# A change to a kernel

A Trainium2 kernel in raw Bass. Each change is traced through the code before it is run; then its result is given, and at the end why.

## The inputs

From the reference program:

~~~python
D_MODEL = 2048
BATCH = 1
SEQ = 256
DEPTH = 1
CHUNK = 64
D_MIX = D_MODEL
D_LRU = D_MIX // 2
D_POOL = D_MIX - D_LRU
LRU_HEADS = 16
LRU_HEAD_DIM = D_LRU // LRU_HEADS
CONV_WIDTH = 4
LRU_C = 8.0
POOL_WINDOWS = (2, 4, 8, 16)
POOL_GROUPS = len(POOL_WINDOWS)
POOL_GROUP_DIM = D_POOL // POOL_GROUPS
D_FF = ((8 * D_MODEL + 3 * 256 - 1) // (3 * 256)) * 256
N_MOD = 6
EPS = 1e-6
N_HEADS_MLA = 8
Q_LORA_RANK = 512
KV_LORA_RANK = 512
QK_NOPE_DIM = 128
QK_ROPE_DIM = 64
QK_HEAD_DIM = QK_NOPE_DIM + QK_ROPE_DIM
V_HEAD_DIM = 128
MLA_WIDTH = N_HEADS_MLA * V_HEAD_DIM
N_HEADS_SB = 8
SB_HEAD_DIM = 128
SB_WIDTH = N_HEADS_SB * SB_HEAD_DIM
D_FF_2 = -(-8 * D_MODEL // (3 * 256)) * 256
D_IN = Q_LORA_RANK + KV_LORA_RANK + QK_ROPE_DIM + 3 * SB_WIDTH + 2 * D_MODEL
Q_BLOCK = 128
ROPE_THETA = 10000.0
_drawn_inputs = setup_inputs
def setup_inputs(seed=0):
    out = dict(first_inputs(seed))
    for name, value in second_inputs(seed + 1).items():
        if name != "x":
            out[name + "_2"] = value
    return out
def setup_inputs(seed=0):
    import zlib
    import numpy as np
    out = dict(_drawn_inputs(seed))
    spreads = {}
    factors = {'g_norm_mix': 3.612,
     'b_conv': 4.468,
     'b_rg_a': 8.0,
     'b_rg_i': 8.0,
     'ls_pool': 2.705,
     'g_norm_ffn': 3.661,
     'g_norm1_2': 7.178,
     'g_norm2_2': 4.204,
     'g_q_latent_2': 8.0,
     'g_kv_latent_2': 8.0,
     'g_q_head_2': 8.0,
     'g_k_head_2': 8.0}
    for name, (base, spread) in spreads.items():
        noise = np.random.default_rng([zlib.crc32(name.encode()), seed]).standard_normal(out[name].shape)
        drawn = base * np.exp(spread * noise) if base else spread * noise
        out[name] = __import__('jax').numpy.asarray(drawn.astype(out[name].dtype))
    for name, factor in factors.items():
        out[name] = (out[name] * factor).astype(out[name].dtype)
    return out
~~~

## The kernel

This version passes the check below. Parts that the changes do not touch are left out, as marked.

~~~python
import numpy as np
from contextlib import ExitStack
import concourse.bass as bass
from concourse import mybir
F32 = mybir.dt.float32
F32R = mybir.dt.float32r
I32 = mybir.dt.int32
ALU = mybir.AluOpType
ACT = mybir.ActivationFunctionType
AX_X = mybir.AxisListType.X
T = 256
D = 2048
P = 128
KT = D // P
D_FF = 5632
LRU = 1024
HEADS = 8
EPS = 1e-6
COLS = 512
# ... lines 20 to 25 left out
COL = {}
# ... lines 27 to 38 left out
LAT = [("A", 8), ("B", 12), ("C", 16), ("A", 0), ("B", 4), ("A", 20), ("B", 24)]
# ... lines 40 to 42 left out
MERGED = (2, 3, 0, 1)
Q_WIN1, Q_LAT, Q_PROJ_B, Q_PROJ_A, Q_WOUT2 = 0, 4, 6, 8, 10
NATIVE = ((0, 24), (2 * U_WOUT1, 2 * U_FFN1))
def native_before(s):
    return sum(max(0, min(s, last) - first) for first, last in NATIVE)
ADA_OUT, ADA_2 = 4 * 16 + 40, 10 * 16
def ada_slot(at):
    if at < 4 * 16:
        return at % 8
    if at < ADA_OUT or at >= ADA_2:
        return at % 4
# ... lines 54 to 60 stand in the diff
          (3, 2), (3, 3), (3, 0), (3, 1)]
W_OUT1_PAIR = "BACB"
PIECES = [(0, 0), (1, 0), (0, 1), (1, 1), (2, 0), (2, 1), (3, 0), (3, 1)]
DOWN_LAST = [(0, 0), (0, 1), (1, 0), (1, 1), (0, 2), (1, 2), (0, 3), (1, 3)]
RING3 = ((2 * U_FFN1, 2 * U_WIN2 + 30), (2 * U_WOUT2 + 8, 2 * N_UNITS))
def ring(s):
    if s < 26:
        return s % 2, s
    for first, last in RING3:
        if first <= s < last:
# ... lines 71 to 76 left out
        self.at, self.start, self.per, self.turn = 0, 0, 0, None
# ... lines 78 to 81 left out
        self.at, self.per = self.start + self.per * turns, 0
    def value(self, more=0, times=1, over=1):
        n = (self.at + more) // over * times
        if not self.per:
            return n
        assert self.per % over == 0
        return self.turn * (self.per // over * times) + n
# ... lines 89 to 91 left out
        self.A, self.B, self.C = Count(), Count(), Count()
        self.ada, self.ada_group = Count(), Count()
        self.gate, self.hid = Count(), Count()
        self.quad, self.chain = Count(), Count()
# ... lines 96 to 110 left out
def build(nc, x, c_rows, positions, rows_src, weights, ada_w, base_const, att_const, rg_a, rg_i, w_pool, out):
    w_in, w_out, w_gate, w_up, w_down, w_in2, w_uq, w_ukv, w_pa, w_pb, w_out2, w_ffin2, w_ffout2 = weights
    with ExitStack() as ctx:
# ... lines 114 to 130 left out
        X = place("X", [P, 2, D])
# ... lines 132 to 144 left out
        PRM = place("PRM", [P, BLOCKS * P])
        MOD = place("MOD", [P, 192])
        BASE = place("BASE", [P, N_BASE])
        CA = place("CA", [P, 32])
        MC = place("MC", [P, 16])
        SM = place("SM", [P, 64])
# ... lines 151 to 154 left out
        yt = yf.rearrange("p (a b) -> p a b", a=2)
        ident, ones = BASE[:, IDENT:IDENT + P], BASE[:, ONES:ONES + P]
        tiles = lambda a, n: rf[:, a * T:(a + n) * T]
        ADA = [tiles(64 + 4 * i, 4) for i in range(4)] + [tiles(n, 4) for n in (4, 8, 12, 40)]
# ... lines 159 to 177 left out
        XT = [quad_of(16 + 4 * q) for q in range(4)]
        XP = [tiles(16 + 4 * n, 4).rearrange("p (a b) -> p a b", a=2) for n in range(2)]
        x_hat_of = lambda k: tiles(0, 16).rearrange("p (a b) -> p a b", a=2) if k == 1 else yt
# ... lines 181 to 191 left out
        RS1, TOTAL = SM[:, 48:50], SM[:, 56:58]
# ... lines 193 to 199 left out
        gf_row = next(src for block_at, r, n, c0, c1, src in rows_src if (block_at * P + r, n) == (gf_at, KT))\
            .rearrange("(o r) n -> o (r n)", o=1)
        sem = lambda n: ctx.enter_context(nc.semaphore(n))
        raw_in = [sem(f"raw_in{i}") for i in range(4)]
# ... lines 204 to 213 stand in the diff
            sem(n) for n in ("mix_w", "base_in", "c_in", "con_in", "pos_in", "rows_in", "x_rows"))
        c_t, prm_t, prm_ready, praw_zero, cact = (
            sem(n) for n in ("c_t", "prm_t", "prm_ready", "praw_zero", "cact"))
        sq_ready, ms_ready, rt_ready = (sem(n) for n in ("sq_ready", "ms_ready", "rt_ready"))
        x_step, x_gained, gf_in = sem("x_step"), sem("x_gained"), sem("gf_in")
        row_mm, row_ev, row_out, gt_row = sem("row_mm"), sem("row_ev"), sem("row_out"), sem("gt_row")
        gate_done, up_done, hid_t, hid_hi, hid_lo = (
            sem(n) for n in ("gate_done", "up_done", "hid_t", "hid_hi", "hid_lo"))
        conv_step, lam_done, c8_done, rg_mm, rg_sig, a_done, tanh_done, gelu_done, m2_done, root_done = (
            sem(n) for n in ("conv_step", "lam_done", "c8_done", "rg_mm", "rg_sig", "a_done", "tanh_done",
                             "gelu_done", "m2_done", "root_done"))
        conv_first, ix_done = sem("conv_first"), sem("ix_done")
        bands, pooled_mm, pooled, pool_mm, pool_ev = (
            sem(n) for n in ("bands", "pooled_mm", "pooled", "pool_mm", "pool_ev"))
        lat_sq, lat_ss, lat_ms, lat_rt, lat_ev, ang_done, trig_done = (
            sem(n) for n in ("lat_sq", "lat_ss", "lat_ms", "lat_rt", "lat_ev", "ang_done", "trig_done"))
        z_mm, z_dve, z_act, sp_done, u_mm, w_dve, a_act, y_mm, y_ev = (
            sem(n) for n in ("z_mm", "z_dve", "z_act", "sp_done", "u_mm", "w_dve", "a_act", "y_mm", "y_ev"))
        hd_sq, hd_ss, hd_ms, hd_rt, rope_in, rope_swap, hd_scaled = (
            sem(n) for n in ("hd_sq", "hd_ss", "hd_ms", "hd_rt", "rope_in", "rope_swap", "hd_scaled"))
        s_mm, s_dve, p_act, p_dve, pt_mm, pt_ev, o_mm, o_ev = (
            sem(n) for n in ("s_mm", "s_dve", "p_act", "p_dve", "pt_mm", "pt_ev", "o_mm", "o_ev"))
        s_out = sem("s_out")
        tiny_set = sem("tiny_set")
        m_turned = sem("m_turned")
# ... lines 239 to 241 left out
        def _(sp):
            c = Counts()
            def slot_free():
                last = 2 * (c.unit.at - 4)
                if any(first <= last < end for first, end in NATIVE):
                    sp.wait_ge(pe_sub, last + 2)
                elif last >= 0:
                    sp.wait_ge(lo_done, c.unit.value(-3, times=2) - native_before(last))
                c.unit.at += 1
                return (c.unit.at - 1) % 4
            def load(w, k, col):
                slot = slot_free()
                sp.dma_start(RAW[slot][:, :, :], w[:, bass.ds(k, 4), bass.ds(col, COLS)]).then_inc(raw_in[slot], 16)
# ... lines 255 to 257 left out
            def row_to_dram(k):
                sp.wait_ge(row_ev, k + 1)
                sp.dma_start(row_dram[k:k + 1, :].rearrange("o (r n) -> (o r) n", n=P), ROW16[:, :]).then_inc(row_out, 16)
            def row_from_dram(k, freed, value):
                sp.wait_ge(freed, value)
                sp.wait_ge(row_out, 16 * (k + 1))
                sp.dma_start(GT_ROW, row_dram[k:k + 1, :].to_broadcast([P, D])).then_inc(gt_row, 16)
            def ffn(k, wg, gcol, wu, ucol, wd):
                def gate_up(i):
                    group(wg, gcol + i * COLS)
                    group(wu, ucol + i * COLS)
                def down(i):
                    for n in range(4):
                        load(wd, i * 4, n * COLS)
# ... lines 272 to 274 left out
                with sp.Fori(2, NF - 2) as i:
# ... lines 276 to 281 left out
                for n in range(4):
                    load(wd, (NF - 3) * 4, n * COLS)
                    if n == 0:
                        row_from_dram(k, x_step, 4 * k)
                gate_up(NF - 1)
                for f, n in DOWN_LAST:
                    load(wd, (NF - 2 + f) * 4, n * COLS)
# ... lines 289 to 300 stand in the diff
                load(w_out, 4 * q, g * COLS)
                if n == 7:
                    row_to_dram(0)
                if n == 9:
# ... lines 305 to 311 left out
            with sp.Fori(0, 2) as i:
# ... lines 313 to 316 left out
            slot = slot_free()
            dst = RAW[slot][:, :, :].rearrange("p a (b n) -> p (a b) n", n=P)
            for half in (0, 64):
                sp.dma_start(dst[:, :, half:half + 64], w_in2[:, :, 1024:1088]).then_inc(raw_in[slot], 16)
            row_to_dram(2)
            with sp.Fori(3, 7) as i:
# ... lines 323 to 326 left out
            def heads(w, per, at, n, first, count):
                slot = slot_free()
                for k in range(4):
                    sp.dma_start(RAW[slot][:, k, :].rearrange("p (h n) -> p h n", n=n),
                                 w[:, k, :].rearrange("p (h m) -> p h m", m=per)[:, first:first + count, at:at + n])\
                        .then_inc(raw_in[slot], 16)
# ... lines 333 to 353 left out
            for n in range(4):
                for tb in range(2):
                    if n < 3 or tb:
                        sp.wait_ge(x_step, 12 + n + 1)
                    else:
                        sp.wait_ge(x_half, 4)
                    sp.dma_start(out[tb * P:(tb + 1) * P, n * 512:(n + 1) * 512], X[:, tb, n * 512:(n + 1) * 512])\
                        .then_inc(s_out, 16)
            sp.wait_ge(s_out, 8 * 16)
        EXTRA = {U_KPE: 1, **{U_LAT + n: 3 for n in range(7)}}
        def landed(eng, c):
            n = c.unit.at
            extra = sum(v for u, v in EXTRA.items() if u % 4 == n % 4 and u <= n)
            eng.wait_ge(raw_in[n % 4], c.unit.value(0, times=16, over=4) + 16 * (1 + extra))
        @block.gpsimd
        def _(pool):
            c = Counts()
            def ada(layer, col):
                for k in range(KT):
                    if layer == 0:
                        slot = ada_slot(c.ada.at)
                        if slot >= 8 and ada_uses(c.ada.at) == 0:
                            pool.wait_ge(pe_sub, 2 * U_WOUT1)
                        else:
                            pool.wait_ge(ada_op, ada_last(c.ada.at) + 1)
                    else:
                        slot = c.ada.at % 4
                        pool.wait_ge(ada_op, c.ada.value(-3))
# ... lines 382 to 403 stand in the diff
                    pool.dma_start(dst[64 * half:64 * half + 64, :, 64 * half:64 * half + 64], w[half])\
                        .then_inc(mix_w, 16)
            pool.dma_start(tiles(56, 8).rearrange("p (g n) -> p g n", n=T), w_pool).then_inc(mix_w, 16)
            for b in (4, 5, 6, 7, 8, 9, 10, 11):
                ada(0, b * ADA_COLS)
            pool.wait_ge(x_step, 4)
            pool.dma_start(GF_ROW, gf_row.to_broadcast([P, D])).then_inc(gf_in, 16)
            with pool.Fori(0, 10) as i:
                c.enter(i, ada=KT)
                ada(1, i * ADA_COLS)
            c.leave(10)
            pool.wait_ge(ada_op, c.ada.value())
# ... lines 416 to 418 left out
            for g in (10, 11):
                ada(1, g * ADA_COLS)
        @block.scalar
        def _(act):
            c = Counts()
            def step(ins):
                c.chain.at += 1
                ins.then_inc(act_chain, 1)
                act.wait_ge(act_chain, c.chain.value())
            def hi(n=1):
                for _ in range(n):
                    half, slot = c.sub.at % 2, c.unit.at % 4
# ... lines 431 to 442 left out
            def split(waits, src=YF, first=0):
                for q, (s, v) in enumerate(waits, first):
                    act.wait_ge(s, v)
                    nc.scalar.activation(H[:, 4 * q:4 * q + 4, 0:T], src[:, 4 * q:4 * q + 4, :], ACT.Copy)\
                        .then_inc(h_hi, 1)
            def split_merged(n):
                act.wait_ge(m_turned, n + 1)
                nc.scalar.activation(H[:, 4 * MERGED[n]:4 * MERGED[n] + 4, 0:T], four("D"), ACT.Copy).then_inc(h_hi, 1)
# ... lines 451 to 468 left out
            def squares_last(k, tb):
# ... lines 470 to 472 left out
                ins = nc.scalar.activation(JUNK[tb], X[:, tb, 1536:2048], ACT.Square,
# ... lines 474 to 479 left out
            def rms(k, rs=RS1):
                act.wait_ge(ms_ready, k + 1)
                nc.scalar.activation(rs, rs, ACT.Sqrt).then_inc(rt_ready, 1)
            def root(k, tb):
                act.wait_ge(ms_ready, 2 * k + tb)
                nc.scalar.activation(RS[:, 2 * tb:2 * tb + 2], MS[:, 2 * tb:2 * tb + 2], ACT.Sqrt, scale=1.0 / D)\
                    .then_inc(rt_ready, 1)
            def root_table(k):
                nc.scalar.activation(SM[:, 60 + k:61 + k], ones[:, 0:1], ACT.Sqrt)
            def affine_first(q):
# ... lines 490 to 498 stand in the diff
                if n >= 4:
                    act.wait_ge(h_tb, 8 * (k - 1) + n - 4 + 1)
                for t in range(4):
                    ins = nc.scalar.activation(FT[n % 4][:, t, :], PAIR[pairs[q % 2]][:, tb, t * P:(t + 1) * P],
                                               ACT.Identity, scale=MC[:, 4 * q + t:4 * q + t + 1],
                                               bias=MOD[:, shift + 4 * q + t:shift + 4 * q + t + 1])
# ... lines 505 to 526 left out
            def gate_row(k):
# ... lines 528 to 530 left out
                nc.scalar.activation(ROW16[:, :], MISC[0:KT, 0:P], ACT.Copy).then_inc(row_ev, 1)
# ... lines 532 to 539 left out
            def ffn(k, skip, final=False):
                def gate():
# ... lines 542 to 544 left out
                    nc.scalar.activation(G, flat("A"), ACT.Silu).then_inc(gate_done, 1)
                    c.gate.at += 1
                def hidden(dst=HID):
                    act.wait_ge(hid_t, c.hid.value(1))
                    nc.scalar.activation(dst[:, :, 0:T], four("B"), ACT.Copy).then_inc(hid_hi, 1)
# ... lines 550 to 583 left out
            for block_at, r, n, c0, c1, src in rows_src:
                if block_at == BLOCKS - 1:
                    act.wait_ge(praw_zero, 1)
                act.dma_start(PRAW[r:r + n, block_at, c0:c1], src).then_inc(rows_in, 16)
# ... lines 588 to 593 stand in the diff
            act.wait_ge(xt_in, 4)
            soft = SM[:, 8:16]
            act.wait_ge(prm_ready, 1)
            step(nc.scalar.activation(soft, PRM[:, COL["lru_lambda"]:COL["lru_lambda"] + 8], ACT.Abs))
            step(nc.scalar.activation(soft, soft, ACT.Exp, scale=-1.0))
            nc.scalar.activation(soft, soft, ACT.Ln, bias=1.0).then_inc(lam_done, 1)
# ... lines 600 to 602 left out
            def conv_first_tap(t):
                nc.scalar.activation(R[:, 24 + t, :], R[:, t, :], ACT.Identity, scale=tap(3, t),
                                     bias=PRM[:, COL["b_conv"] + t:COL["b_conv"] + t + 1]).then_inc(conv_first, 1)
            def sigmoids(n):
                act.wait_ge(rg_mm, 4 * n + 4)
                name, kind = ("b_rg_a", "b_rg_i")[n // 2], n // 2
                for t in range(n % 2 * 4, n % 2 * 4 + 4):
                    nc.scalar.activation(R[:, 32 + 8 * kind + t, :], flat("C")[:, t % 4 * T:(t % 4 + 1) * T],
                                         ACT.Sigmoid, bias=PRM[:, COL[name] + t:COL[name] + t + 1]).then_inc(rg_sig, 1)
            def pooled_out(n):
                act.wait_ge(pooled_mm, n + 1)
                nc.scalar.activation(POOLED[n], four("C"), ACT.Copy).then_inc(pooled, 1)
            def pool_out(n):
                for t in range(4):
                    act.wait_ge(pool_mm, 4 * n + t // 2 * 2 + 2)
                    at = COL["ls_pool"] + 4 * n + t
                    nc.scalar.activation(YF[:, 8 + 4 * n + t, :], four("C")[:, t, :], ACT.Copy, scale=PRM[:, at:at + 1])\
# ... lines 620 to 622 left out
            nc.scalar.activation(tiles(0, 4), flat("A"), ACT.Copy).then_inc(free["A"], 1)
            hi(2)
            act.wait_ge(pe_sub, 22)
            nc.scalar.activation(tiles(4, 4), flat("B"), ACT.Copy).then_inc(free["B"], 1)
            act.wait_ge(pe_sub, 24)
            act.wait_ge(free["A"], 1)
# ... lines 629 to 631 left out
            for s in range(2, 24):
                hi()
                if s == 2:
                    nc.scalar.activation(tiles(16, 4), flat("C"), ACT.Copy).then_inc(free["C"], 1)
# ... lines 636 to 639 left out
                    copy_out("A", tiles(20, 4))
# ... lines 641 to 661 left out
            nc.scalar.activation(tiles(12, 4), flat("A"), ACT.Copy).then_inc(free["A"], 1)
            act.wait_ge(m2_done, 1)
            nc.scalar.activation(tiles(32, 8), tiles(48, 8), ACT.Sqrt, scale=-1.0).then_inc(root_done, 1)
            act.wait_ge(free["A"], 3)
# ... lines 666 to 689 left out
                    copy_out("A", tiles(24, 4))
# ... lines 691 to 697 left out
                    copy_out("A", tiles(0, 4))
            win_body(8)
            for s in range(16):
# ... lines 701 to 708 left out
                    copy_out("A", tiles(16, 4))
                if s == 8:
                    act.wait_ge(tiny_set, 1)
                    act.wait_ge(lat_ss, 2)
                    nc.scalar.activation(YF[:, 8:10, :], MISC.rearrange("p (a b) -> p a b", a=2), ACT.Ln, bias=TINY,
                                         scale=1.0 / 512).then_inc(lat_ms, 1)
                if s == 10:
                    act.wait_ge(lat_ms, 1)
                    nc.scalar.activation(YF[:, 8:10, :], YF[:, 8:10, :], ACT.Exp, scale=-0.5).then_inc(lat_rt, 1)
            hi(2)
            copy_out("B", tiles(20, 4))
            for hp in range(4):
                for s in range(16):
                    hi()
                    if s == 1 and hp == 0:
                        act.wait_ge(pe_sub, c.sub.value(-2))
                        nc.scalar.activation(KPE, PAIR["C"][:, 0, 0:T], ACT.Copy).then_inc(free["C"], 1)
# ... lines 726 to 732 left out
                    if s == 5:
                        nc.scalar.activation(tiles(81, 3), tiles(81, 3), ACT.Ln, bias=1.0).then_inc(z_act, 1)
                    if s == 7 and hp == 1:
                        act.wait_ge(lat_ev, 1)
                        nc.scalar.activation(HQ[:, :, 0:T], R[:, 0:4, :], ACT.Copy).then_inc(h_hi, 1)
                    if s == 9:
                        copy_out("A", tiles(8 * hp + 32, 4), ACT.Sigmoid)
# ... lines 740 to 758 left out
            def head_inverse(hp):
# ... lines 760 to 762 left out
                nc.scalar.activation(tiles(73, 4), flat("CCAA"[hp]), ACT.Ln, bias=TINY, scale=1.0 / 192).then_inc(hd_ms, 1)
                act.wait_ge(hd_ms, hp + 1)
                nc.scalar.activation(tiles(73, 4), tiles(73, 4), ACT.Exp, scale=-0.5).then_inc(hd_rt, 1)
            split([(lat_ev, 1)], src=R, first=1)
            for n in range(7):
# ... lines 768 to 774 left out
                if n == 3:
                    act.wait_ge(free["A"], A_LAT - 1)
# ... lines 777 to 782 left out
            act.wait_ge(free["A"], A_LAT)
# ... lines 784 to 790 left out
            for hp in range(4):
# ... lines 792 to 802 left out
                nc.scalar.activation(SC, PAIR["B"][:, :, 0:384], ACT.Copy).then_inc(pt_ev, 1)
# ... lines 804 to 807 left out
                nc.scalar.activation(yf[:, 2 * hp * T:(2 * hp + 2) * T], MISC, ACT.Copy).then_inc(o_ev, 1)
# ... lines 809 to 824 left out
        def _(dve):
            c = Counts()
            def step(ins):
                c.chain.at += 1
                ins.then_inc(dve_chain, 1)
                dve.wait_ge(dve_chain, c.chain.value())
            def lo(n=1):
                for _ in range(n):
                    half, slot = c.sub.at % 2, c.unit.at % 4
                    j, _ = ring(c.sub.at)
                    dve.wait_ge(hi_done, c.sub.value(1) - native_before(c.sub.at))
                    nc.vector.tensor_tensor(WLO[j][:, :, :], RAW[slot][:, 2 * half:2 * half + 2, :],
                                            WHI[j][:, :, :].bitcast(F32), ALU.subtract).then_inc(lo_done, 1)
                    c.sub.at += 1
                    c.unit.at += half
# ... lines 840 to 846 stand in the diff
                scalar = CA[:, 16 * layer + kt:16 * layer + kt + 1]
                if kt == 0:
                    if c.ada_group.at:
                        dve.wait_ge(ada_red, c.ada_group.value())
                    ins = nc.vector.tensor_scalar(acc, ADA[slot], scalar, None, ALU.mult)
                else:
                    dve.wait_ge(ada_op, c.ada.value())
                    ins = nc.vector.scalar_tensor_tensor(acc, ADA[slot], scalar, acc, ALU.mult, ALU.add)
                ins.then_inc(ada_op, 1)
                c.ada.at += 1
            def ada_beside(layer, s, subs):
                for kt in range(KT):
                    if ADA_AFTER[subs][kt] == s:
                        ada(kt, layer)
                if s == subs - 1:
                    ada_end()
            def ada_end():
                dve.wait_ge(ada_red, c.ada_group.value(1))
                if c.ada_group.at < 4:
                    q = c.ada_group.at
                    quad = lambda t: t[:, 0:32].rearrange("p (w n) -> p w n", w=2)[:, :, 4 * q:4 * q + 4]
                    nc.vector.tensor_tensor(quad(MOD), SMALL[:, 0:8].rearrange("p (w n) -> p w n", w=2), quad(PRM), ALU.add)\
# ... lines 869 to 872 left out
                if c.ada_group.at < 10:
                    nc.vector.tensor_tensor(MOD[:, bass.ds(at, 8)], SMALL[:, 0:8], PRM[:, bass.ds(at, 8)], ALU.add)\
                        .then_inc(ada_bias, 1)
                else:
                    step(nc.vector.tensor_reduce(SUM8, flat("D").rearrange("p (a b) -> p a b", a=8), AX_X, ALU.add))
                    nc.vector.tensor_tensor(MOD[:, bass.ds(at, 8)], SUM8, PRM[:, bass.ds(at, 8)], ALU.add)\
                        .then_inc(ada_bias, 1)
                c.ada_group.at += 1
            def split(n_quads=4, src=YF, first=0):
                for q in range(first, first + n_quads):
                    c.quad.at += 1
                    dve.wait_ge(h_hi, c.quad.value())
                    nc.vector.tensor_tensor(H[:, 4 * q:4 * q + 4, T:2 * T], src[:, 4 * q:4 * q + 4, :],
                                            H[:, 4 * q:4 * q + 4, 0:T].bitcast(F32), ALU.subtract).then_inc(h_quad, 1)
            def split_merged(n):
                c.quad.at += 1
                dve.wait_ge(h_hi, c.quad.value())
                quad = slice(4 * MERGED[n], 4 * MERGED[n] + 4)
                nc.vector.tensor_tensor(H[:, quad, T:2 * T], four("D"), H[:, quad, 0:T].bitcast(F32), ALU.subtract)\
                    .then_inc(h_quad, 1)
            def mean_squares(k, squares):
                dve.wait_ge(sq_ready, squares)
                step(nc.vector.tensor_reduce(RS1, SS[:, 0:8].rearrange("p (a b) -> p a b", a=2), AX_X, ALU.add))
                nc.vector.tensor_scalar(RS1, RS1, 1.0 / D, EPS, ALU.mult, ALU.add).then_inc(ms_ready, 1)
            def modulation(gain, scale, groups, more=None):
                dve.wait_ge(ada_bias, groups)
                ins = nc.vector.scalar_tensor_tensor(MC[:, :], MOD[:, scale:scale + 16], 1.0, PRM[:, gain:gain + 16],
                                                     ALU.add, ALU.mult)
                if more is not None:
                    step(ins)
                    ins = nc.vector.tensor_tensor(MC[:, :], MC[:, :], PRM[:, more:more + 16], ALU.mult)
# ... lines 904 to 918 stand in the diff
            def gated(src, k, n):
                dve.wait_ge(gt_row, 16 * (k + 1))
                return nc.vector.tensor_tensor(TMP, src, row(GT_ROW, n), ALU.mult)
            def add_gated(k, n):
                nc.vector.tensor_tensor(chunk(X, n), TMP, chunk(X, n), ALU.add).then_inc(x_step, 1)
                dve.wait_ge(x_step, 4 * k + n + 1)
            def last_half(pair, k, tb, freed, end):
# ... lines 926 to 936 left out
                ins = nc.vector.tensor_tensor(X[:, tb, 1536:2048], TMP[:, tb, :], X[:, tb, 1536:2048], ALU.add)
# ... lines 938 to 943 left out
                if k == 1:
                    dve.wait_ge(gf_in, 16)
                    dve.wait_ge(sq_ready, 9 + 4)
                    nc.vector.tensor_tensor(GAINED[1][:, tb, :], X[:, tb, 1536:2048], GF_ROW[:, 1536:2048], ALU.mult)\
# ... lines 948 to 962 left out
            def x_hat(k, n):
                q, tb = PIECES[n]
                nc.vector.tensor_scalar(x_hat_of(k)[:, tb, q * 512:(q + 1) * 512], X[:, tb, q * 512:(q + 1) * 512],
                                        RS[:, 2 * tb + 1:2 * tb + 2], None, ALU.mult).then_inc(xhat, 1)
            def h_piece(k, n):
                q, tb = PIECES[n]
                quad, cols = slice(4 * q, 4 * q + 4), slice(tb * P, (tb + 1) * P)
                dve.wait_ge(ft_in, 8 * (k - 1) + n + 1)
                step(nc.vector.tensor_copy(H[:, quad, cols], FT[n % 4]))
                nc.vector.tensor_tensor(H[:, quad, T + tb * P:T + (tb + 1) * P], FT[n % 4],
                                        H[:, quad, cols].bitcast(F32), ALU.subtract).then_inc(h_tb, 1)
# ... lines 974 to 1014 left out
            def ffn(k, a_free, c_free, skip, layers):
# ... lines 1016 to 1042 left out
                def last_gained(n):
# ... lines 1044 to 1046 left out
                    nc.vector.tensor_tensor(GAINED[n % 2], chunk(X, n), row(GF_ROW, n), ALU.mult).then_inc(x_gained, 1)
# ... lines 1048 to 1071 left out
                for s in range(16):
# ... lines 1073 to 1077 left out
                    if s == 2:
                        dve.wait_ge(free["A"], freed[0] - 1)
# ... lines 1080 to 1101 left out
            def modulation_quad(q):
# ... lines 1103 to 1106 left out
                nc.vector.scalar_tensor_tensor(MC[:, at], MOD[:, 16 + 4 * q:20 + 4 * q], 1.0, PRM[:, gain:gain + 4], ALU.add,
                                               ALU.mult).then_inc(mc_done, 1)
            def window_bands():
                dve.wait_ge(x_turned, 4)
                step(nc.vector.memset(yf[:, 0:5 * WIDE], 0.0))
                step(nc.vector.tensor_copy(BAND[0][:, 16:16 + P], ident))
                for g in range(4):
                    s = 1 << g
                    step(nc.vector.tensor_tensor(BAND[g + 1][:, 16:], BAND[g][:, 16:], BAND[g][:, 16 - s:WIDE - s], ALU.add))
                for g in range(4):
                    first = BASE[:, INV + 16 * g:INV + 16 * g + 16]
                    for out_, w in ((RIGHT[g], P), (LEFT[g], 144)):
                        step(nc.vector.scalar_tensor_tensor(out_, BAND[g + 1][:, 16:16 + w], 1.0 / (2 << g),
                                                            BAND[0][:, 16:16 + w], ALU.mult, ALU.subtract))
                    step(nc.vector.tensor_tensor(LEFT[g][:, 0:16], BAND[g + 1][:, 16:32], first, ALU.mult))
                    ins = nc.vector.tensor_tensor(LEFT[g][:, 0:16], LEFT[g][:, 0:16], ident[:, 0:16], ALU.subtract)
                    if g < 3:
                        step(ins)
                ins.then_inc(bands, 1)
            for g in range(4):
                for kt in range(KT):
                    ada(kt, 0, (ACC, G)[g % 2])
# ... lines 1129 to 1142 stand in the diff
                                                            0.0, SM[:, 8:16], ALU.min, ALU.subtract))
# ... lines 1144 to 1149 stand in the diff
                n, kt = next(rest)
                ada(kt, 0, (ACC, G)[n % 2])
                if n >= 5 and kt == (8, 12)[n == 9]:
                    ada_end()
# ... lines 1154 to 1193 left out
            def residual_of(n, last, freed):
                dve.wait_ge(pe_sub, 2 * U_WOUT1 + last + 1)
# ... lines 1196 to 1261 left out
            for hp in range(4):
                for s in range(16):
# ... lines 1264 to 1279 left out
                    if s == 8 and hp == 1:
                        c.quad.at += 1
                        dve.wait_ge(h_hi, c.quad.value())
# ... lines 1283 to 1294 left out
            col = lambda name: PRM[:, COL[name]:COL[name] + 1]
            def rope_gains(hp):
                dve.wait_ge(hd_sq, 1 + 3 * (hp + 1))
                if hp == 0:
                    nc.vector.tensor_scalar(KPE, KPE, col("k_rope"), None, ALU.mult).then_inc(rope_in, 1)
# ... lines 1300 to 1337 left out
                step(nc.vector.scalar_tensor_tensor(SC, PAIR["A"][:, :, 0:384], 192 ** -0.5, both(MLA_NEG), ALU.mult,
                                                    ALU.add))
# ... lines 1340 to 1409 left out
        def _(pe):
# ... lines 1411 to 1466 left out
            def group(pair, src=H, k0=0, units=4, kind="W", quads=None, ada_after=None, counted=True, then={},
                      order=range(4), turned=None, tail=False):
                begin = 0
                if turned is not None:
# ... lines 1471 to 1489 left out
                    then = {**then, 3: lambda: [turn(k, n, pairs) for n in (6, 7)]}
# ... lines 1491 to 1506 left out
            def ada_sum(acc=ACC):
                pe.wait_ge(ada_op, c.ada_group.value(1, times=KT))
# ... lines 1509 to 1514 left out
            def ada_turn():
                pe.wait_ge(ada_op, c.ada_group.value(1, times=KT))
# ... lines 1517 to 1521 left out
            def turn_first():
                pe.wait_ge(ada_bias, c.ada_group.value())
                for q in range(4):
                    pe.wait_ge(xhat, q + 1)
# ... lines 1526 to 1528 left out
                    for t in range(4):
                        for tb in range(2):
                            at = (4 * q + t) * P
                            ins = nc.tensor.transpose(o[:, t, tb * P:(tb + 1) * P], yt[:, tb, at:at + P], ident)
# ... lines 1533 to 1536 left out
            def turn(k, n, pairs):
                q, tb = PIECES[n]
                pe.wait_ge(xhat, 8 * k - 4 + n + 1)
# ... lines 1540 to 1546 left out
            def row_turn(k, gate, groups):
# ... lines 1548 to 1550 left out
                nc.tensor.transpose(MISC[0:KT, 0:P], MOD[:, gate:gate + KT], ident).then_inc(row_mm, 1)
            def w_out_groups(quads, order=range(4), first={}):
# ... lines 1553 to 1555 left out
                for g in range(4):
                    group("AB"[g % 2], kind="T", quads=quads if g == 0 else None,
                          then={s: lambda at=8 * g + s: after(at) for s in range(8)}, order=range(4) if g else order,
                          tail=g == 3)
            def raw_of(sub):
# ... lines 1561 to 1567 stand in the diff
                    if first and s == 0 and used.at:
# ... lines 1569 to 1574 stand in the diff
                                         src[:, t0, :], begin and t % 2 == 0, last and s + k == 2)
                        else:
                            for tb in range(2):
                                ins = mm(o[:, tb, :], src[:, t0, tb * P:(tb + 1) * P], w[:, k, :], begin,
                                         last and s + k == 2)
                    ins.then_inc(pe_sub, 1)
                    c.sub.at += 1
                    if s in then:
                        then[s]()
                used.at += last
            def native_by_tokens(pair, src):
                w = [raw_of(c.sub.at + s) for s in range(2)]
                for tb in range(2):
                    for t0 in range(4):
                        ins = mm(PAIR[pair][:, tb, :], src[:, t0, tb * P:(tb + 1) * P], w[t0 // 2][:, t0 % 2, :], False,
                                 t0 == 3)
                        if tb and t0 % 2:
# ... lines 1592 to 1596 left out
            def ffn(k, beside, gate_at):
# ... lines 1598 to 1611 left out
                def down(ada_after=None, then=lambda n: {}):
                    pe.wait_ge(hid_lo, c.hid.value(1))
                    pe.wait_ge(gate_done, c.gate.value())
                    for n in range(4):
                        group("AC"[n % 2], kind="T", src=HID, units=1, ada_after=ada_after if n == 2 else None,
                              then=then(n))
# ... lines 1618 to 1636 left out
                down(ada_after=0 if beside else None, then=lambda n: {1: row_read} if n == 1 else {})
# ... lines 1638 to 1654 left out
            nc.tensor.transpose(MISC[:, 0:32], CRAW, ident[0:32, 0:32]).then_inc(c_t, 1)
            pe.wait_ge(cact, 1)
            pe.wait_ge(rows_in, 16 * len(rows_src))
            pe.wait_ge(praw_zero, 1)
            for n in range(BLOCKS):
                ins = nc.tensor.transpose(MISC[:, n * P:(n + 1) * P], PRAW[:, n, :], ident)
            ins.then_inc(prm_t, 1)
            turn_first()
# ... lines 1663 to 1671 stand in the diff
                    pe.wait_ge(conv_step, 12 * (n + 1))
                if n == 0:
                    pe.wait_ge(pool_chain, 1)
# ... lines 1675 to 1678 left out
                for t in range(n % 2 * 4, n % 2 * 4 + 4):
                    mm(flat("C")[:, t % 4 * T:(t % 4 + 1) * T], tiles(48 + 4 * kind, 4)[:, t * P:(t + 1) * P],
                       R[:, 24 + t, :], True, True).then_inc(rg_mm, 1)
            def windows(n):
# ... lines 1683 to 1685 left out
                else:
                    pe.wait_ge(free["A"], 2)
# ... lines 1688 to 1729 left out
            for n in range(2):
                group("A", then={7: lambda: pe.wait_ge(row_ev, 3)} if n == 0 else {})
# ... lines 1732 to 1739 left out
            group("B", ada_after=5, then={4: lambda: pe.wait_ge(lat_ms, 1)})
# ... lines 1741 to 1804 left out
            pe.wait_ge(free["A"], A_LAT)
# ... lines 1806 to 1852 left out
            for n in range(4):
                group("AB"[n % 2], units=2, kind="T", quads=None if n else Q_PROJ_A,
                      then={2: lambda: merged_turn(n - 1)} if n else {})
# ... lines 1856 to 1859 left out
def kernel(**inputs):
# ... lines 1861 to 1870 left out
    weights = [ktiles(n) for n in ("w_in", "w_out", "w_ffn_gate", "w_ffn_up", "w_ffn_down", "w_in_2", "w_uq_2",
                                   "w_ukv_2", "w_proj_mla_2", "w_proj_sb_2", "w_out_2", "w_ffn_in_2",
                                   "w_ffn_out_2")]
    ada_w = [ktiles("w_ada"), ktiles("w_ada_2")]
# ... lines 1875 to 1901 left out
    row, col = i[:, None], i[None, :]
# ... lines 1903 to 1911 left out
    for at in (0, 2 * P):
# ... lines 1913 to 1921 left out
~~~

## The check

Each version is built for the chip and then run in the instruction-level simulator with its race detector on. The run must end, and the outputs must be finite and agree with the reference within bounds. A version can fail by a data race, a semaphore race, a deadlock, NaN or inf, wrong values, a read of memory that it has not written, or a refusal by the build. The simulator fills memory that was never written with NaN and refuses most reads of bytes that still belong to an earlier tile. The race detector takes semaphore waits and drains, with what follows from them, as order. Queue order serves between TensorE's matmuls and transposes, except in the row-tile case below; on another engine it does not order a compute instruction's write after an earlier compute instruction's read, whatever the distance. It also counts as data races, when nothing orders them, two engines on one PSUM bank and 32-partition quadrant, reads included; two matmuls from different row tiles of one tiling mode into one bank and quadrant; and two Pool instructions in which different Q7 cores both read or both write the same 16 partitions, the cores being counted from each operand's start partition. A wait on an engine's compute instruction covers its earlier compute instructions. Most reads of SBUF or PSUM bytes last written under another tensor's name are refused, padding included.

## Change 1, to the kernel above

~~~diff
--- before.py
+++ after.py
@@ -54,7 +54,7 @@
     m = (at - ADA_OUT) % 12
     return m if m < 4 else 4 + m
 def ada_uses(at):
-    return sum(ada_slot(n) == ada_slot(at) for n in range(at))
+    return sum(ada_slot(n) == ada_slot(at) for n in range(0 if at < 4 * KT else 4 * KT, at))
 def ada_last(at):
     return max(n for n in range(at) if ada_slot(n) == ada_slot(at))
 W_OUT1 = [(0, 2), (0, 3), (1, 2), (1, 3), (2, 2), (2, 3), (0, 0), (0, 1), (1, 0), (1, 1), (2, 0), (2, 1),
@@ -204,10 +204,12 @@
         hi_done, lo_done, pe_sub = sem("hi_done"), sem("lo_done"), sem("pe_sub")
         pe_tb = sem("pe_tb")
         free = {p: sem(f"free_{p}") for p in "ABC"}
+        quad_in = [sem(f"quad_in{i}") for i in range(8)]
         ada_in = [sem(f"ada_in{i}") for i in range(16)]
         ada_op, ada_red, ada_bias = sem("ada_op"), sem("ada_red"), sem("ada_bias")
         yf_quad, h_hi, h_quad = sem("yf_quad"), sem("h_hi"), sem("h_quad")
         xhat, x_turned, xt_in, mc_done = sem("xhat"), sem("x_turned"), sem("xt_in"), sem("mc_done")
+        x_tile, rs_done = sem("x_tile"), sem("rs_done")
         ft_in, h_tb, x_half = sem("ft_in"), sem("h_tb"), sem("x_half")
         act_chain, dve_chain, pool_chain = sem("act_chain"), sem("dve_chain"), sem("pool_chain")
         mix_w, base_in, c_in, con_in, pos_in, rows_in, x_rows = (
@@ -289,12 +291,27 @@
             sp.dma_start(BASE[:, :], base_const).then_inc(base_in, 16)
             for n, source in enumerate(c_rows):
                 sp.dma_start(CRAW[16 * n:16 * n + 16, :], source).then_inc(c_in, 16)
-            for tb in range(2):
-                sp.dma_start(X[:, tb, :], x[tb * P:(tb + 1) * P, :]).then_inc(x_rows, 16)
-            sp.wait_ge(ada_op, 4)
+            def ada_quad(q, between):
+                for k in range(KT):
+                    slot = c.ada.at % 8
+                    if c.ada.at >= 8:
+                        sp.wait_ge(ada_op, c.ada.at - 7)
+                    sp.dma_start(ADA[slot].rearrange("p (w n) -> p w n", w=2),
+                                 ada_w[0][:, k, :].rearrange("p (w n) -> p w n", w=6)[:, 0:2, q * 512:(q + 1) * 512])\
+                        .then_inc(quad_in[slot], 16)
+                    c.ada.at += 1
+                    if k in between:
+                        between[k]()
+            def x_load():
+                for tb in range(2):
+                    sp.dma_start(X[:, tb, :], x[tb * P:(tb + 1) * P, :]).then_inc(x_rows, 16)
+            of_quad = lambda q, n: load(w_in, 4 * q, (0, COLS, 2 * LRU)[n])
+            x_load()
             for q in range(4):
-                for col in (0, COLS, 2 * LRU):
-                    load(w_in, 4 * q, col)
+                ada_quad(q, {n: lambda n=n: of_quad(q - 1, n // 4) for n in (4, 8)} if q else {})
+                of_quad(q, 0)
+            for n in (1, 2):
+                of_quad(3, n)
             for col in (2 * LRU + COLS, LRU, LRU + COLS):
                 group(w_in, col)
             for n, (g, q) in enumerate(W_OUT1):
@@ -382,22 +399,13 @@
                     pool.dma_start(ADA[slot], ada_w[layer][:, k, bass.ds(col, ADA_COLS)])\
                         .then_inc(ada_in[slot], 16)
                     c.ada.at += 1
-            def ada_quad(q):
-                for k in range(KT):
-                    slot = c.ada.at % 8
-                    if c.ada.at >= 8:
-                        pool.wait_ge(ada_op, c.ada.value(-7))
-                    pool.dma_start(ADA[slot].rearrange("p (w n) -> p w n", w=2),
-                                   ada_w[0][:, k, :].rearrange("p (w n) -> p w n", w=6)[:, 0:2, q * 512:(q + 1) * 512])\
-                        .then_inc(ada_in[slot], 16)
-                    c.ada.at += 1
             def step(ins):
                 c.chain.at += 1
                 ins.then_inc(pool_chain, 1)
                 pool.wait_ge(pool_chain, c.chain.value())
-            for q in range(4):
-                ada_quad(q)
+            c.ada.at = 4 * KT
             step(pool.memset(tiles(48, 8), 0.0))
+            pool.wait_ge(ada_op, c.ada.at - 2)
             for n, w in enumerate((rg_a, rg_i)):
                 dst = tiles(48 + 4 * n, 4).rearrange("p (t j) -> p t j", j=P)
                 for half in range(2):
@@ -490,9 +498,8 @@
                 act.wait_ge(mc_done, q + 1)
                 for t in range(4):
                     at = 4 * q + t
-                    ins = nc.scalar.activation(XT[q][:, t, :], XT[q][:, t, :], ACT.Identity, scale=MC[:, at:at + 1],
-                                               bias=MOD[:, at:at + 1])
-                ins.then_inc(h_hi, 1)
+                    nc.scalar.activation(XT[q][:, t, :], XT[q][:, t, :], ACT.Identity, scale=MC[:, at:at + 1],
+                                         bias=MOD[:, at:at + 1]).then_inc(x_tile, 1)
             def affine(k, n, shift, pairs):
                 q, tb = PIECES[n]
                 act.wait_ge(x_turned, 8 * k - 4 + n + 1)
@@ -588,6 +595,12 @@
             for n in range(4):
                 squares(n, x_rows, 32)
             rms(0)
+            act.wait_ge(rs_done, 1)
+            for q in range(4):
+                for tb in range(2):
+                    ins = nc.scalar.activation(yt[:, tb, q * 512:(q + 1) * 512], X[:, tb, q * 512:(q + 1) * 512],
+                                               ACT.Copy, scale=RS1[:, tb:tb + 1])
+                ins.then_inc(xhat, 1)
             for q in range(4):
                 act.wait_ge(x_turned, q + 1)
                 nc.scalar.activation(XT[q], four("DC"[q % 2]), ACT.Copy).then_inc(xt_in, 1)
@@ -840,7 +853,7 @@
             def ada(kt, layer, acc=ACC):
                 if layer == 0:
                     slot = ada_slot(c.ada.at)
-                    dve.wait_ge(ada_in[slot], 16 * ada_uses(c.ada.at) + 16)
+                    dve.wait_ge((quad_in if c.ada.at < 4 * KT else ada_in)[slot], 16 * ada_uses(c.ada.at) + 16)
                 else:
                     slot = c.ada.at % 4
                     dve.wait_ge(ada_in[slot], c.ada.value(4 * ada_uses(ADA_2) + 4 - ADA_2, times=16, over=4))
@@ -904,15 +917,9 @@
                 ins.then_inc(mc_done, 1)
             def normed():
                 dve.wait_ge(rt_ready, 1)
-                step(nc.vector.reciprocal(RS1, RS1))
-                for q in range(4):
-                    for tb in range(2):
-                        ins = nc.vector.tensor_scalar(yt[:, tb, q * 512:(q + 1) * 512], X[:, tb, q * 512:(q + 1) * 512],
-                                                      RS1[:, tb:tb + 1], None, ALU.mult)
-                    ins.then_inc(xhat, 1)
+                nc.vector.reciprocal(RS1, RS1).then_inc(rs_done, 1)
             def split_affine(q):
-                c.quad.at += 1
-                dve.wait_ge(h_hi, c.quad.value())
+                dve.wait_ge(x_tile, 4 * q + 4)
                 step(nc.vector.tensor_copy(H[:, 4 * q:4 * q + 4, 0:T], XT[q]))
                 nc.vector.tensor_tensor(H[:, 4 * q:4 * q + 4, T:2 * T], XT[q],
                                         H[:, 4 * q:4 * q + 4, 0:T].bitcast(F32), ALU.subtract).then_inc(h_quad, 1)
@@ -1129,14 +1136,14 @@
                     if g == 0 and kt == 9:
                         dve.wait_ge(prm_t, 1)
                         nc.vector.tensor_copy(PRM[:, :], MISC[:, 0:BLOCKS * P]).then_inc(prm_ready, 1)
+                    if g == 0 and kt == 5:
                         mean_squares(0, 4)
+                    if g == 0 and kt == 6:
                         normed()
                     if g and kt == 2:
                         modulation_quad(g - 1)
                     if g and kt == 9:
                         split_affine(g - 1)
-                    if g == 1 and kt == 12:
-                        window_bands()
                     if g == 2 and kt == 12:
                         dve.wait_ge(lam_done, 1)
                         step(nc.vector.scalar_tensor_tensor(SM[:, 0:8], PRM[:, COL["lru_lambda"]:COL["lru_lambda"] + 8],
@@ -1144,6 +1151,7 @@
                         nc.vector.tensor_scalar(SM[:, 0:8], SM[:, 0:8], 8.0, None, ALU.mult).then_inc(c8_done, 1)
             modulation_quad(3)
             split_affine(3)
+            window_bands()
             c.unit.at, c.sub.at = 12, 24
             rest = iter(ADA_REST)
             def ada_rest():
@@ -1561,7 +1569,7 @@
                 unit = sub // 2
                 pe.wait_ge(raw_in[unit % 4], 16 * (unit // 4) + 16)
                 return RAW[unit % 4][:, sub % 2 * 2:sub % 2 * 2 + 2, :]
-            def native(pair, src, quad, first, last, kind, then={}):
+            def native(pair, src, quad, first, last, kind, then={}, tile=None):
                 used, o = c.all[pair], PAIR[pair]
                 for s in range(2):
                     w = raw_of(c.sub.at)
@@ -1569,6 +1577,8 @@
                         pe.wait_ge(free[pair], used.value())
                     for k in range(2):
                         t0, begin = 2 * s + k, first and s + k == 0
+                        if tile is not None:
+                            tile(t0)
                         if kind == "W":
                             for t in range(4):
                                 ins = mm(o[:, t // 2, (t % 2) * T:(t % 2 + 1) * T], w[:, k, t * P:(t + 1) * P],
@@ -1663,9 +1673,9 @@
             pe.wait_ge(xt_in, 4)
             for q in range(4):
                 ada_sum((ACC, G)[q % 2])
-                pe.wait_ge(h_hi, q + 1)
                 for pair, kind in (("A", "W"), ("B", "W"), ("C", "T")):
-                    native(pair, XT[q], q, q == 0, q == 3, kind)
+                    tile = (lambda n: pe.wait_ge(x_tile, 4 * q + n + 1)) if pair == "A" else None
+                    native(pair, XT[q], q, q == 0, q == 3, kind, tile=tile)
             def gates(n):
                 kind = n // 2
                 if n < 2:
~~~

### Trace

1. The diff, in order.
- `ada_uses` counts from 64 for positions of 64 and above.
- New semaphores: `quad_in[0..7]`, `x_tile`, `rs_done`.
- SP takes over `ada_quad`. X loads first, and w_in units are interleaved.
- Pool drops `ada_quad`, sets `c.ada.at = 64`, clears `tiles(48, 8)` early, then waits `ada_op >= 62`.
- ACT `affine_first` increments `x_tile` per tile instead of `h_hi` per quad.
- ACT now writes `yt` from X scaled by `RS1`, and increments `xhat`.
- DVE `ada` waits on `quad_in` for positions below 64. `normed` is only the reciprocal. `split_affine` waits on `x_tile`.
- DVE moves `mean_squares` to kt 5 and `normed` to kt 6 of group 0. `window_bands` goes after `split_affine(3)`.
- PE `native` gains per-tile waits on `x_tile`, and the `h_hi` wait goes.

2. Do the ada counts agree? Positions 0..63 use slots at%8, eight uses each: `quad_in` reaches 16 on position 0, 32 on position 8 and 128 on position 56, matching `16 * ada_uses + 16`. Position 64 is slot 0 with zero uses, so it waits `ada_in[0] >= 16`, and Pool's first increment there supplies it. Before writing, Pool waits `ada_op >= ada_last(64)+1 = 57`, so use 56 has been read. Slot 0 has 10 uses in 64..103 and 5 in 104..159. Layer 1 at 192 gives (192+60+4-160)//4*16 = 384, the 24th use. The counts agree.

3. Can SP deadlock? Loads come in order (0,0), (0,1), (0,2), (1,0), ... as before. The lambda's `q` is used inside its own trip, so late binding is harmless. The first blocking one is unit 4, after k=4 of quad 2, at `pe_sub >= 2`. That needs `x_tile` 1..4, hence `mc_done` 1 from group 1 kt 2, whose ada load 18 is already issued. Unit 7, in quad 3 after k=4, needs `pe_sub >= 8`: unit 3 with XT[1], hence group 2 kt 2, position 34, issued. Unit 10 needs 14 after all 64 ada loads. Slot reuse at position 8 waits `ada_op >= 1`, which is the reader of position 0. No cycle.

4. Do `h_hi` and `c.quad` still agree? ACT loses four increments and DVE loses four `c.quad.at += 1`, so `c.quad.value()` in `split` matches again. `x_tile` reaches 4 per quad: PE asks 4q+t0+1 before its A matmuls, and B and C follow on the same queue. DVE asks 4q+4. Closed.

5. Is `yt` ordered? DVE signals `rs_done` on the reciprocal, and ACT waits 1 before reading `RS1`. That chain includes `sq_ready >= 4` and `x_rows`. `xhat` receives four increments as before. `window_bands` waits `x_turned >= 4` before clearing `yf`, so the PE reads of `yt` are over.

6. Pool's early memset touches tiles 48..55, and it previously ran after `ada_op >= 56`. Other early users of those tiles would stand in left-out placement lines, so nothing follows from it. Its DMAs follow the memset through `step`.

7. What did the old position of `normed` order besides `RS1`? Old DVE order in group 0, kt 9 was: `dve.wait_ge(prm_t, 1)`, `tensor_copy(PRM, MISC[:, 0:BLOCKS * P])`, then `mean_squares`, `normed`, `xhat`. So any PE instruction behind `xhat >= 1` came after the MISC read. Now `xhat` comes from ACT behind `rs_done`, signalled at kt 6. The MISC read stays at kt 9.

8. What does PE do behind `xhat`? It transposes PRAW into `MISC[:, n*P:(n+1)*P]`, increments `prm_t`, and the next printed line is `turn_first()`. That waits `ada_bias >= 0`, which is met already, then `xhat >= 1`, then transposes `yt` into `o[:, t, tb*P:...]`. ACT reads the result as `four("DC"[q % 2])`, so q=0 fills D: 4 x 256 fp32 = 1024 columns, two banks.

9. Does D hold MISC? PSUM has 8 banks of 512 fp32 per partition (the Trainium skill, "PSUM — Partial Sum Buffer"). A, B and C are used as two-bank pairs, six banks. D spans two, which makes eight. MISC is used as `rearrange("p (a b) -> p a b", a=2)` into [P, 2, 256], a bank's width, during phases in which A, B and C all serve the projections. With the four pairs disjoint, MISC has only D's banks to lie in. `turn_first` guarding D by `ada_bias`, the semaphore of the DVE read of `SMALL`, fits D being the small banks. The placement lines themselves are left out.

10. Is there another path from the PRM copy to the q=0 transposes? `xhat` 1 depends on `rs_done`, `rt_ready`, `ms_ready`, `sq_ready` and `x_rows`, none after kt 9. ACT's `prm_ready` wait stands after its `xhat` and `xt_in` work. The PE waits `cact`, `rows_in` and `praw_zero` precede the copy. SP's ada waits do not reach PE before the q=0 transposes. Lines 1526 to 1528, three lines inside the loop, are not printed; the printed lines hold no `prm_ready` wait on PE.

11. Real sequence: `rs_done` at kt 6, ACT writes 2 x 512 columns of `yt`, then PE writes D, while DVE works through ada steps 7, 8 and 9, each about 1024 elements and each needing its load. The PE write and DVE read of one bank are unordered. If PE wins, PRM receives pieces of x. The same skill page says the chip does not arbitrate a bank shared by TensorE and VectorE, which must be separated by semaphore.

12. Ranking: counts, SP progress and the per-tile handoff close. The open access is the DVE read of MISC at kt 9 against the PE transposes into D, whose former order came from `normed` following the copy. It is missing on every schedule in the printed lines, and the race would be reported before any wrong PRM value reaches an output. The forecast is a data race, with the unseen three lines and the inferred MISC placement as the reservation.

Verdict before the run: it fails with a data race (chance of passing: 24 in 100).

### Result

The version failed with a data race.

~~~text
PsumBankConflict: PSUM bank conflict (core 0): DVE READ(PS3) and the earlier PE WRITE(PS3) both use PSUM bank 7, partitions 0-31, and nothing orders them: the earlier instruction is PE instruction #12 and engine DVE is only synchronized with PE instructions through #4.
Prior Instruction I-6635 :  PE Matmult out=[dt.float32@PS3_set+896:[[1024, 128], [1, 128]]] in=[dt.float32@BASE_69_set:[[320, 128], [1, 128]], dt.float32@YF_58_set+2432:[[4096, 128], [1, 128]]] start_tensor_calc=True stop_tensor_calc=True is_transpose=True tile_size=(128, 128) tile_position=(0, 0)  update:S[x_turned]++1
Current Instruction I-3526 : DVE TensorCopy wait:S[prm_t]>=1 out=[dt.float32@PRM_67_set:[[384, 128], [1, 384]]] in=[dt.float32@PS3_set+512:[[1024, 128], [1, 384]]]  update:S[prm_ready]++1
  Fi
~~~

## Trying a fix

Steps 7 to 11 found it: PE's q=0 transpose at `PS3_set+896` and DVE's MISC read from `PS3_set+512` for PRM share bank 7. Only `prm_ready` marks that read finished, so PE must wait for it before `turn_first()`; the early `normed` can stay.

~~~diff
--- before.py
+++ after.py
@@ -1670,4 +1670,5 @@
                 ins = nc.tensor.transpose(MISC[:, n * P:(n + 1) * P], PRAW[:, n, :], ident)
             ins.then_inc(prm_t, 1)
+            pe.wait_ge(prm_ready, 1)
             turn_first()
             pe.wait_ge(xt_in, 4)
~~~

PE now writes D only after the kt 9 copy has incremented `prm_ready`. That copy needs `prm_t`, which PE has already incremented, ACT's `cact`, `sq_ready` and `rt_ready` ahead of it on DVE, none of which waits for PE work behind the new wait, and ada loads that SP recycles on `ada_op` alone, so no cycle forms. No count changes. The remaining risk is a second race, hidden until now, from Pool's early memset, the moved `window_bands` or the `x_tile` handoff, where left-out lines matter; the printed ones show none. Chance of passing: 83 in 100.

The patched version passed the check.

The pass confirms the order of DVE's copy before PE's writes, though the patched version was not run on a chip. It cures the fault, giving up the first transposes' overlap with the DVE steps up to kt 9. "Only `prm_ready` marks that read finished" is false: `ada_op` at 11 covers the copy too. "PE must wait" is also too strong: `normed()` after the copy would serve, but gives up its early place.

## Why change 1 failed

The deciding rule, stated by the check and by the Trainium skill's page "PSUM — Partial Sum Buffer", is that two engines on one bank and quadrant need ordering, whichever columns they use. Before the change, `normed` raised `xhat` after the copy on DVE, so PE's wait covered it. That page reports collision errors and wrong reads on trn2; results on a chip could therefore be wrong.

The trace in hindsight. The forecast was right. Step 7 decided it by asking what the old place of `normed` ordered besides `RS1`; steps 8 and 10 followed PE to D and found no other path in the printed lines. Step 9 inferred from the bank count that MISC lies in D, as the placement lines are left out; the message settles that the two share a bank. Step 10 left three unprinted lines of `turn_first` open; the message shows that nothing in them ordered the pair. Step 6 also rested on left-out placement for the early clear of `tiles(48, 8)`; the patched version passes with it unchanged.

To carry over. When a semaphore's increment moves to another engine or ahead of other work, list every earlier instruction that its old position covered, and check that each one that shares bytes, or a PSUM bank and quadrant, with what runs behind the wait is still ordered.
